# A change to a kernel

A Trainium2 kernel in raw Bass. Each change is traced through the code before it is run; then its result is given, and at the end why.

## The inputs

From the reference program:

~~~python
D_MODEL = 1024
BATCH = 1
SEQ = 256
DEPTH = 2
D_MIX = D_MODEL
HEAD_DIM = 64
A_HEADS = 6
A_DIM = A_HEADS * HEAD_DIM
IDX_HEADS = 4
IDX_DIM = 64
TOPK_MAX = 256
Q_BLOCK = 128
B_HEADS = 6
B_DK = 64
B_DV = 64
B_DIM = B_HEADS * B_DV
HGRN_CHUNK = 64
C_GROUPS = 4
C_DIM = D_MIX - A_DIM - B_DIM
C_GROUP_DIM = C_DIM // C_GROUPS
C_CHUNK = 128
ROPE_THETA = 10000.0
F_DENSE = 2816
N_EXPERTS = 8
TOP_K = 2
F_EXPERT = 3584
N_DENSE = (DEPTH + 1) // 2
N_MOE = DEPTH // 2
EPS = 1e-6
IN_WIDTHS = (A_DIM, HEAD_DIM, HEAD_DIM, IDX_HEADS * IDX_DIM, IDX_DIM, IDX_HEADS, B_HEADS * B_DK, B_HEADS * B_DK, B_HEADS * B_DV, B_HEADS * B_DV, 2 * C_DIM)
IN_DIM = sum(IN_WIDTHS)
N_HEADS = 16
HEAD_DIM_2 = D_MODEL // N_HEADS
HD = N_HEADS * HEAD_DIM_2
ROT_DIM = HEAD_DIM_2 // 4
ROPE_THETA_2 = 500000.0
N_KV_GROUPS = 2
HEADS_PER_GROUP = N_HEADS // N_KV_GROUPS
CMP_LEN = 32
CMP_STRIDE = 16
CMP_HIDDEN = 256
SLC_LEN = 64
SLC_TOPK = 16
WIN = 512
D_FF = 2816
CONV_W = 3
RMS_EPS = 1e-6
def setup_inputs(seed=0):
    out = dict(first_inputs(seed))
    for name, value in second_inputs(seed + 1).items():
        if name != "x":
            out[name + "_2"] = value
    return out
def setup_inputs(seed=0):
    import zlib
    import numpy as np
    out = dict(_drawn_inputs(seed))
    spreads = {}
    factors = {'hgrn_out_norm': 5.776,
     'gmlp_vnorm_g': 6.969,
     'gmlp_vnorm_b': 5.397,
     'gmlp_b_s': 8.0,
     'a_norm_2': 4.771,
     'a_b_f_2': 2.905,
     'a_q_gain_2': 8.0,
     'a_k_gain_2': 7.431,
     'kv_norm_2': 8.0,
     'kc_pe_2': 8.0,
     'vc_pe_2': 62.87,
     'kc_gain_2': 22.422,
     'ks_gain_2': 8.0,
     'kw_gain_2': 8.0,
     'b_norm_2': 8.0,
     'b_b_gate_2': 47.689,
     'b_q_gain_2': 8.0,
     'f_norm_2': 2.732,
     'f_conv_b_2': 5.722}
    for name, (base, spread) in spreads.items():
        noise = np.random.default_rng([zlib.crc32(name.encode()), seed]).standard_normal(out[name].shape)
        drawn = base * np.exp(spread * noise) if base else spread * noise
        out[name] = __import__('jax').numpy.asarray(drawn.astype(out[name].dtype))
    for name, factor in factors.items():
        out[name] = (out[name] * factor).astype(out[name].dtype)
    return out
~~~

## The kernel

This version passes the check below. Parts that the changes do not touch are left out, as marked.

~~~python
from contextlib import ExitStack, contextmanager
import numpy as np
import concourse.bass as bass
from concourse import mybir
F32 = mybir.dt.float32
F32R = mybir.dt.float32r
I32 = mybir.dt.int32
U32 = mybir.dt.uint32
ALU = mybir.AluOpType
ACT = mybir.ActivationFunctionType
AX = mybir.AxisListType
P = 128
D = 1024
KC = D // P
T = 256
TB = T // P
HD = 64
EPS = 1e-6
NEG = -1e30
GONE = -3e38
# ... lines 21 to 25 left out
IN_DIM = 2884
F_DENSE = 2816
N_EXPERTS, F_EXPERT = 8, 3584
HEADS2 = 16
FA_DIM = 3 * D + HEADS2
N_CMP = 15
KV_DIM = 768
NSA_DIM = D + 3 * HEADS2
MOE_SLOTS = 6 * N_EXPERTS * F_EXPERT // 512
FG = 512
NT = FG // P
# ... lines 37 to 42 left out
C_ID = 0
# ... lines 44 to 84 left out
        self.parts, self.nth, self.first, self.last, self._at = [], [], [], [], []
        n = 0
        for kind, nh, W, turn in parts:
# ... lines 88 to 112 left out
    def got(self, sem, k=1):
        self.waited[sem] = self.waited.get(sem, 0) + k
        return self._value(self.waited[sem], sem)
    def sent(self, sem, k=1):
        self.signalled[sem] = self.signalled.get(sem, 0) + k
        return self._value(self.signalled[sem], sem)
    @contextmanager
    def loop(self, n, rates):
        before = (dict(self.waited), dict(self.signalled))
# ... lines 122 to 130 left out
def build(nc, a, consts, out):
    with ExitStack() as ctx:
        def semaphore(name):
            return ctx.enter_context(nc.semaphore(name))
# ... lines 135 to 157 left out
        gain_free = semaphore("gain_free")
# ... lines 159 to 163 left out
        cmp_free = semaphore("cmp_free")
        w_used = semaphore("w_used")
# ... lines 166 to 171 left out
        x_ready = semaphore("x_ready")
# ... lines 173 to 177 left out
        heads_tr = semaphore("heads_tr")
# ... lines 179 to 207 left out
        conv_tr = semaphore("conv_tr")
        conv_sb = semaphore("conv_sb")
        raw_tr = semaphore("raw_tr")
# ... lines 211 to 217 stand in the diff
        bgate_added = semaphore("bgate_added")
        gates_sig = semaphore("gates_sig")
        lin_evac = semaphore("lin_evac")
        rows_ready = semaphore("rows_ready")
# ... lines 222 to 230 left out
        heads_ready = semaphore("heads_ready")
# ... lines 232 to 244 left out
        dup_ready = semaphore("dup_ready")
        blk_lo = semaphore("blk_lo")
        cmp_out = semaphore("cmp_out")
        kc_normed = semaphore("kc_normed")
        dve_step = semaphore("dve_step")
# ... lines 250 to 253 left out
        ld_cmp = semaphore("ld_cmp")
        ld_gain = semaphore("ld_gain")
# ... lines 256 to 260 left out
        def sb(name, shape, dt=F32):
# ... lines 262 to 266 left out
        xT_hi = sb("xT_hi", [P, KC, T], F32R)
        xT_lo = sb("xT_lo", [P, KC, T], F32R)
        aT_hi = sb("aT_hi", [P, NT, T], F32R)
        aT_lo = sb("aT_lo", [P, NT, T], F32R)
        X = sb("X", [P, TB, D])
        Zf = sb("Z", [P, TB * FA_DIM])
        mix = sb("mix", [P, TB, D])
# ... lines 274 to 277 left out
        ps = ctx.enter_context(nc.psum_tensor("ps", [P, 8, 512], F32))
        ident = const[:, C_ID:C_ID + P]
        ones = const[:, C_M01 + P:C_M01 + 2 * P]
        def zrows(width):
            return Zf[:, 0:TB * width].rearrange("p (b n) -> p b n", b=TB)
        acc = Zf[:, 0:2048].rearrange("p (b n) -> p b n", b=TB)
        H = Zf[:, 2048:4096].rearrange("p (b n) -> p b n", b=TB)
# ... lines 285 to 298 left out
        rstd = sm(2)
        stat_a = sm(32)
        stat_b = sm(32)
        rowmax, negmax, rowsum, rinv = (sm(16, i=4) for _ in range(4))
        cos1, sin1 = sm(64, b=2), sm(64, b=2)
        cos2, sin2 = sm(16, b=2), sm(16, b=2)
        cosc, sinc = sm(8), sm(8)
# ... lines 306 to 327 left out
        ar = Cut(arena)
        mod = ar(3 * D, m=3)
        a1 = ar.at
        attP = ar(1024)
# ... lines 332 to 337 left out
        attP_b = ar(1024)
        idx_rel = ar(1024)
# ... lines 340 to 342 left out
        ar.at = a1
        h_QK = ar(1536)
        h_W = ar(1536, i=2)
        ar.at = a1 + 6144
# ... lines 347 to 357 left out
        ar.at = a1 + 3072
# ... lines 359 to 362 left out
        ar.at = 0
        kvT = ar(4 * T, n=4)
        kv_v = ar(512, b=2)
        kcT = ar(32, g=2)
        vcr = ar(128, rows=N_CMP, g=2)
        b2 = ar.at
        attP2 = ar(1024)
        attT2 = ar(1024)
        qa, ka = ar(TB * HEADS2 * 66, b=2), ar(TB * HEADS2 * 66, b=2)
        attP2b, attT2b = ar(1024), ar(1024)
# ... lines 373 to 380 stand in the diff
        convT = ar(44 * 4)
        conv_rows = ar(512, j=4)
# ... lines 383 to 408 stand in the diff
        both = [("heads", 4, 66, None)] * 2
        four = [("full", 4, (b + 1) * P, "only") for b in range(TB)]
        fa = Attention(both + both + four + both + four + both + four + four, count)
# ... lines 412 to 414 left out
        def twice(x, shape):
            return x.unsqueeze(2).to_broadcast(shape)
# ... lines 417 to 425 left out
        ar.at = a1
# ... lines 427 to 443 left out
        ksg, kwg, kcg = lp[:, 144:208], lp[:, 208:272], lp[:, 272:336]
        bgate = lp[:, 336:384]
        nqg = lp[:, 384:448]
        plan = []
        def rows(w, c0, nk, f0, nf):
# ... lines 449 to 457 left out
        def linears():
# ... lines 459 to 467 left out
            for n in "kv":
                w = a[f"{n}c_w1_2"]
                s[f"{n}c"] = [(8, 256, rows(w, 0, 8, 0, 256)), (8, 256, rows(w, 8, 8, 0, 256))]
            s["nsa_in"] = linear_slots(a["b_w_in_2"][0], NSA_DIM)
            s["nsa_out"] = linear_slots(a["b_w_out_2"][0], D)
            return s
# ... lines 474 to 480 stand in the diff
        def first_slot(i):
            return max(0, 6 * i - 2)
        def gate_slot(g):
            return max(0, 3 * g - 1)
        LEN, BASE = [], {}
# ... lines 486 to 495 left out
        def _(sp):
# ... lines 497 to 499 left out
            def load(src, nk, nf):
                nonlocal n
                r = n % RAW
                if n >= RAW:
                    sp.wait_ge(w_used, n - RAW + 1)
                dst = raw[:, r, 0:nk * nf].rearrange("p (k f) -> p k f", k=nk)
                sp.dma_start(dst, src).then_inc(raw_full[r], 16)
                n += 1
# ... lines 508 to 556 left out
        def _(pool):
            counts = Counts(pool)
            got, sent = counts.got, counts.sent
            def load(dst, src, sem, **how):
                pool.dma_start(dst, src, **how).then_inc(sem, 16)
# ... lines 562 to 567 left out
            def gain_row(src):
                pool.wait_ge(gain_free, got(gain_free))
                load(gain, src.partition_broadcast(P), ld_gain)
# ... lines 571 to 606 left out
            gain_row(a["a_norm_2"][0])
            def conv_params(l):
                pool.wait_ge(conv_free, got(conv_free))
                load(conv_rows[0:44, 0:3, :], a["f_conv_w_2"][l].rearrange("j (t p) -> t j p", p=P), ld_conv)
                load(conv_rows[0:44, 3, :], a["f_conv_b_2"][l].rearrange("(t p) -> t p", p=P), ld_conv)
# ... lines 612 to 623 stand in the diff
            counts = Counts(act)
            got, sent = counts.got, counts.sent
            n, stop = [0], [ROUTED]
            def split():
# ... lines 628 to 630 left out
                if k >= HI:
                    act.wait_ge(w_used, k - HI + 1)
                act.activation(w_hi[:, k % HI, 0:LEN[k]], raw[:, r, 0:LEN[k]], ACT.Copy).then_inc(w_hi_ready, 1)
                n[0] += 1
            def upto(k):
                while n[0] <= min(k, stop[0] - 1):
                    split()
            def linear(name):
                upto(BASE[name] + len(SL[name]) - 1 + HI - 1)
            def experts(to, base):
                def silu(i, k):
                    act.wait_ge(w_used, k + 1)
# ... lines 643 to 645 left out
                def act_high():
                    act.wait_ge(to.act_tr, got(to.act_tr))
                    act.activation(aT_hi[:, :, 0:P], ps[:, 2, :].rearrange("p (j t) -> p j t", j=NT),
                                   ACT.Copy).then_inc(to.act_hi, 1)
                def gathered_high(e):
                    x0 = e % 2 * P
                    act.wait_ge(to.gathered, got(to.gathered))
                    for k in range(2):
                        act.activation(xT_hi[:, 4 * k:4 * k + 4, x0:x0 + P],
                                       ps[:, 6 + k, :].rearrange("p (c t) -> p c t", c=4),
                                       ACT.Copy).then_inc(to.xg_hi_ready, 1)
                def back_columns():
                    act.wait_ge(to.back_tr, got(to.back_tr))
                    act.activation(backT, ps[:, 3, 0:T], ACT.Copy).then_inc(to.back_sb, 1)
                def expert_rows(k):
                    act.wait_ge(w_used, k + 1)
                    act.activation(e_out.rearrange("p (k n) -> p k n", k=2), ps[:, 4:6, :],
                                   ACT.Copy).then_inc(to.out_sb, 1)
# ... lines 664 to 679 left out
                upto(base + first_slot(len(GROUPS) - 1) + 5 + HI - 1)
                act_high()
# ... lines 682 to 693 stand in the diff
                    act.activation(H[:, b, :], src[:, b, :], ACT.Square, accum_out=sumsq[:, b:b + 1]).then_inc(sumsq_ready, 1)
            def root(x, times=1):
                for _ in range(times):
                    act.wait_ge(root_in, got(root_in))
                    act.activation(x, x, ACT.Sqrt).then_inc(root_out, 1)
            def norm():
                act.wait_ge(x_ready, got(x_ready))
                square_sums(X)
                root(rstd)
                to_columns()
            def attend(at, bufs, Ts, places_of, heads=()):
                heads = iter(heads)
                def exps(i):
                    _, nh, W = at.parts[i]
# ... lines 708 to 714 left out
                def copies(i):
                    kind, nh, W = at.parts[i]
# ... lines 717 to 730 left out
                def out_high(i):
                    act.wait_ge(att_out, at.scored(i))
                    o = at.outs(i) - 1
                    hi, _ = places_of(i)
# ... lines 735 to 744 left out
            def copy_heads(dst, banks, rows_):
                act.wait_ge(heads_tr, got(heads_tr))
                for k, (bank, w) in enumerate(banks):
                    act.activation(dst[0:rows_, 512 * k:512 * k + w], ps[0:rows_, bank, 0:w], ACT.Copy).then_inc(heads_sb, 1)
# ... lines 749 to 843 left out
            act.wait_ge(x_ready, got(x_ready))
# ... lines 845 to 849 left out
            for s in (sinc, cosc):
                act.activation(s[0:N_CMP, :], s[0:N_CMP, :], ACT.Sin).then_inc(sines, 1)
# ... lines 852 to 854 left out
            act.activation(stat_b, stat_b, ACT.Exp, scale=-1.0).then_inc(lf_exp, 1)
            act.wait_ge(lf_exp, sent(lf_exp))
            act.wait_ge(lf_one, got(lf_one))
            act.activation(stat_b, stat_b, ACT.Ln).then_inc(lf_ln, 1)
# ... lines 859 to 862 left out
            def conv_layer(name):
                act.wait_ge(conv_tr, got(conv_tr))
                act.activation(convT, ps[:, 7, 0:176], ACT.Copy).then_inc(conv_sb, 1)
                norm()
                dense(name, True)
# ... lines 868 to 899 stand in the diff
        @block.tensor
        def _(pe):
# ... lines 902 to 908 left out
                return [w[:, k % of, 0:LEN[k]].rearrange("p (k f) -> p k f", k=nk)
                        for w, of in ((w_hi, HI), (w_lo, RAW))]
            def three(out_, lh, ll, rh, rl, start, stop):
# ... lines 912 to 918 stand in the diff
                while i < len(slots):
                    nk, nf, _ = slots[i]
                    per = KC // nk
                    if gi >= 2:
                        pe.wait_ge(lin_evac, got(lin_evac))
                    for part in range(per):
                        hi, lo = slot(nk)
                        for k in range(nk):
                            c = part * nk + k
                            for b in range(blocks):
                                if cond:
                                    xh, xl = (x[:, c // 2, c % 2 * P:c % 2 * P + P] for x in (xT_hi, xT_lo))
                                else:
                                    xh, xl = (x[:, c, b * P:(b + 1) * P] for x in (xT_hi, xT_lo))
# ... lines 933 to 947 stand in the diff
            def attend(at, bufs, Ts, ops):
                def transposed(i):
                    kind, nh, W = at.parts[i]
# ... lines 951 to 970 left out
                def scores(i):
                    q, k, _, heads = ops[i]
                    _, nh, W = at.parts[i]
# ... lines 974 to 982 left out
                def sums(i):
                    v = ops[i][2]
                    _, nh, W = at.parts[i]
# ... lines 986 to 1012 left out
            def dense():
                def hidden(g, m):
                    hi, lo = slot(KC)
# ... lines 1016 to 1119 left out
            for l in range(2):
# ... lines 1121 to 1132 left out
                for b in range(TB):
                    W = (b + 1) * P
# ... lines 1135 to 1161 left out
                def products(level):
                    W = h_W[:, level % 2, :]
# ... lines 1164 to 1251 left out
            pe.wait_ge(heads_ready, got(heads_ready))
# ... lines 1253 to 1264 left out
            def conv_layer(l):
                pe.wait_ge(ld_conv, 32 * (l + 1))
                for j in range(4):
                    last = pe.transpose(ps[:, 7, j * 44:(j + 1) * 44], conv_rows[0:44, j, :], ident[0:44, 0:44])
                last.then_inc(conv_tr, 1)
                pe.wait_ge(conv_sb, got(conv_sb))
                to_columns(H)
                dense()
# ... lines 1273 to 1325 stand in the diff
            def nsa_blocks(hb, copied):
                g = hb // 2
                qT = nqT[hb % 2]
# ... lines 1329 to 1342 left out
        def _(dve):
# ... lines 1344 to 1347 left out
            def split():
                k = n[0]
                dve.wait_ge(w_hi_ready, got(w_hi_ready))
                dve.tensor_tensor(w_lo[:, k % RAW, 0:LEN[k]], raw[:, k % RAW, 0:LEN[k]],
                                  w_hi[:, k % HI, 0:LEN[k]].bitcast(F32), ALU.subtract).then_inc(w_lo_ready, 1)
                n[0] += 1
            def upto(k):
                while n[0] <= min(k, stop[0] - 1):
                    split()
            def step(ins):
                ins.then_inc(dve_step, 1)
                dve.wait_ge(dve_step, sent(dve_step))
            def tt(o, x, y, op):
                step(dve.tensor_tensor(o, x, y, op))
            def ts(o, x, s1, op0, s2=None, op1=None):
                if op1 is None:
                    step(dve.tensor_scalar(o, x, s1, None, op0))
                else:
# ... lines 1366 to 1372 stand in the diff
                    nk, nf, _ = slots[i]
                    per = KC // nk
# ... lines 1375 to 1394 stand in the diff
                dve.wait_ge(sumsq_ready, got(sumsq_ready, 2))
                gains[0] += 16
                dve.wait_ge(ld_gain, gains[0])
                inv_root(rstd, sumsq, D)
                scale = gain
                if adaptive:
                    stt(mod[:, 1, :], mod[:, 1, :], 1.0, gain, ALU.add, ALU.mult)
                    scale = mod[:, 1, :]
                for b in range(TB):
                    stt(H[:, b, :], X[:, b, :], rstd[:, b:b + 1], scale, ALU.mult, ALU.mult)
                    if adaptive:
                        tt(H[:, b, :], H[:, b, :], mod[:, 0, :], ALU.add)
# ... lines 1407 to 1414 stand in the diff
                    dve.wait_ge(lin_evac, sent(lin_evac))
                return evac
            def into_residual(gate):
                def evac(gi, bank, f, nf):
# ... lines 1419 to 1424 left out
                    beat().then_inc(lin_evac, 1)
                    dve.wait_ge(lin_evac, sent(lin_evac))
                return evac
            mods = [0]
            def ada(name):
# ... lines 1430 to 1432 left out
                cb = condT.unsqueeze(2).to_broadcast([P, KC, P])
                dve.tensor_tensor(xT_lo[:, 0:4, :].rearrange("p a (b m) -> p (a b) m", b=2), cb, xT_hi[:, 0:4, :].rearrange("p a (b m) -> p (a b) m", b=2).bitcast(F32), ALU.subtract).then_inc(cond_cols, 1)
# ... lines 1435 to 1438 left out
                def evac(gi, bank, f, nf):
                    dve.tensor_tensor(flat[:, f:f + nf], flat[:, f:f + nf], ps[:, bank, 0:nf], ALU.add).then_inc(lin_evac, 1)
                    dve.wait_ge(lin_evac, sent(lin_evac))
                linear(name, evac)
            def beat():
                return dve.tensor_copy(tick[:, 1:2], tick[:, 0:1])
# ... lines 1445 to 1457 left out
            def rope(x, nh, half, cos, sin, tmp, rows_=P):
                x1, x2 = x[:, :, 0:half], x[:, :, half:2 * half]
                cb = cos.unsqueeze(1).to_broadcast([rows_, nh, half])
                sb_ = sin.unsqueeze(1).to_broadcast([rows_, nh, half])
                t = [m[:, 0:nh * half].rearrange("p (h d) -> p h d", h=nh) for m in tmp]
                for o, x_, y in ((t[0], x1, cb), (t[1], x2, sb_), (t[2], x2, cb), (t[3], x1, sb_)):
                    dve.tensor_tensor(o, x_, y, ALU.mult).then_inc(dve_step, 1)
                dve.wait_ge(dve_step, sent(dve_step, 4))
                tt(x1, t[0], t[1], ALU.subtract)
                tt(x2, t[2], t[3], ALU.add)
            def attend(at, bufs, places_of, ops):
                def maxima(i):
                    _, nh, W = at.parts[i]
# ... lines 1471 to 1475 left out
                    for h in range(nh):
                        dve.tensor_tensor_reduce(
                            out=bufs[s % 3][:, h * 256:h * 256 + W],
                            in0=ps[:, 4 * (1 - s % 2) + h % 2, (h // 2) * 256:(h // 2) * 256 + W], in1=mask,
                            scale=HD ** -0.5, scalar=GONE, op0=ALU.add, op1=ALU.max,
# ... lines 1481 to 1625 left out
            def head_norm(dst, src, nh, g, rows_=P, sq=None):
                x = src
                t = sq[0:rows_, 0:nh * HD].rearrange("p (h d) -> p h d", h=nh)
                tt(t, x, x, ALU.mult)
                step(dve.tensor_reduce(stat_a[0:rows_, 0:nh], t, AX.X, ALU.add))
                inv_root(stat_a[0:rows_, 0:nh], stat_a[0:rows_, 0:nh], HD)
                tt(dst, x, stat_a[0:rows_, 0:nh].unsqueeze(2).to_broadcast([rows_, nh, HD]), ALU.mult)
                tt(dst, dst, g[0:rows_, :].unsqueeze(1).to_broadcast([rows_, nh, HD]), ALU.mult)
# ... lines 1634 to 1647 left out
            for l in range(2):
                ada(f"ada{l}0")
                beat().then_inc(x_ready, 1)
# ... lines 1651 to 1657 stand in the diff
                             cos1[:, b, :], sin1[:, b, :], rope_t)
                for i, col in enumerate((AK, IK)):
                    step(dve.tensor_copy(k_twice[:, i], twice(z[:, :, col:col + HD], [P, TB, 2, HD])))
                dve.tensor_scalar(iw_half, z[:, :, IW:IW + IDX_HEADS], IDX_HEADS ** -0.5, None, ALU.mult).then_inc(heads_ready, 1)
                dve.wait_ge(heads_ready, sent(heads_ready))
                for b in range(TB):
                    W = (b + 1) * P
# ... lines 1665 to 1854 left out
                beat().then_inc(gain_free, 1)
                dve.wait_ge(gain_free, sent(gain_free))
            beat().then_inc(x_ready, 1)
            dve.wait_ge(x_ready, sent(x_ready))
            dve.wait_ge(sumsq_ready, got(sumsq_ready, 2))
            gains[0] += 16
            dve.wait_ge(ld_gain, gains[0])
# ... lines 1862 to 1864 left out
            beat().then_inc(gain_free, 1)
            dve.wait_ge(gain_free, sent(gain_free))
# ... lines 1867 to 1871 left out
            for b in range(TB):
                angles(posf[:, b:b + 1], inv2, 8, sin2[:, b, :], cos2[:, b, :])
            angles(posf[0:N_CMP, 2:3], inv2[0:N_CMP, :], 8, sinc[0:N_CMP, :], cosc[0:N_CMP, :])
            beat().then_inc(angles_ready, 1)
            dve.wait_ge(angles_ready, sent(angles_ready))
            beat().then_inc(x_ready, 1)
# ... lines 1878 to 1884 stand in the diff
            log_sigmoid(fa_logf, fa_logf, lf_t)
            beat().then_inc(fa_logf_ready, 1)
            dve.wait_ge(fa_logf_ready, sent(fa_logf_ready))
            for src0, dst, g in ((0, qa, qg), (D, ka, kg)):
# ... lines 1889 to 1903 left out
            beat().then_inc(heads_ready, 1)
            dve.wait_ge(heads_ready, sent(heads_ready))
# ... lines 1906 to 1911 left out
            beat().then_inc(gain_free, 1)
            dve.wait_ge(gain_free, sent(gain_free))
            linear("fa_out", into_residual(False))
            def conv_layer(name):
                beat().then_inc(x_ready, 1)
                dve.wait_ge(x_ready, sent(x_ready))
# ... lines 1918 to 1922 left out
                beat().then_inc(gain_free, 1)
                dve.wait_ge(gain_free, sent(gain_free))
            conv_layer("conv0")
            beat().then_inc(cmp_free, 1)
# ... lines 1927 to 1996 stand in the diff
            def gates_of(b, hb, kind):
                return z[:, b, D + kind * HEADS2 + 4 * hb:D + kind * HEADS2 + 4 * hb + 4]
# ... lines 1999 to 2010 left out
            beat().then_inc(gain_free, 1)
            dve.wait_ge(gain_free, sent(gain_free))
# ... lines 2013 to 2037 left out
~~~

## The check

Each version is built for the chip and then run in the instruction-level simulator with its race detector on. The run must end, and the outputs must be finite and agree with the reference within bounds. A version can fail by a data race, a semaphore race, a deadlock, NaN or inf, wrong values, a read of memory that it has not written, or a refusal by the build. The simulator fills memory that was never written with NaN and refuses most reads of bytes that still belong to an earlier tile.

## Change 1, to the kernel above

~~~diff
--- before.py
+++ after.py
@@ -211,7 +211,6 @@
         raw_sb = semaphore("raw_sb")
         blk_ready = semaphore("blk_ready")
         blk_hi = semaphore("blk_hi")
-        hid_done = semaphore("hid_done")
         hid_sb = semaphore("hid_sb")
         kc_tr = semaphore("kc_tr")
         kc_sb = semaphore("kc_sb")
@@ -373,8 +372,8 @@
         fa_sq = ar(1024)
         qTb, kTb = ([Zf[:, b * FA_DIM + 1024 * i:b * FA_DIM + 1024 * (i + 1)] for i in range(2)] for b in range(2))
         ar.at = b2 + 2048
-        nq_sq = ar(1024)
-        nrope = [ar(256) for _ in range(4)]
+        attP2d = ar(1024)
+        ar(1024)
         nqT = [ar(512), ar(512)]
         attP2c, attT2c = ar(1024), ar(1024)
         ar.at = b2
@@ -383,26 +382,32 @@
         cgate = ar(1024)
         cval = ar(1024)
         ar.at = b2
-        rawdup = ar(512, b=2)
-        rawT = ar(512)
-        pe_rows = ar(128, rows=16)
-        peT = ar(16)
-        blk32 = ar(480, l=16)
-        hidT = ar(60, c=2)
-        w2c = ar(256)
+        rawdup = [ar(512, b=2) for _ in range(2)]
+        rawT = [ar(512) for _ in range(2)]
+        pe_rows = [ar(128, rows=16) for _ in range(2)]
+        peT = [ar(16) for _ in range(2)]
+        blk32 = [ar(480, l=16) for _ in range(2)]
+        hidT = [ar(60, c=2) for _ in range(2)]
+        w2c = [ar(128) for _ in range(2)]
         kc_n = ar(128, rows=N_CMP, g=2)
         kc_t = ar(128, rows=N_CMP, g=2)
-        kv_sq = ar(512)
+        kv_sq = ar(512, i=2, b=2, h=2)
         crope = [ar(16, rows=N_CMP) for _ in range(4)]
-        krope = [ar(32) for _ in range(4)]
+        krope = [ar(32, b=2, h=2) for _ in range(4)]
         ks_twice = ar(1024, i=2, b=2, g=2, s=2)
         kc_twice = ar(256, rows=N_CMP, g=2, s=2)
+        nrope = [ar(256, b=2, h=HEADS2) for _ in range(4)]
+        zk = Zf[:, 0:TB * KV_DIM].rearrange("p (b n) -> p b n", b=TB)
+        zn = Zf[:, TB * KV_DIM:TB * (KV_DIM + NSA_DIM)].rearrange("p (b n) -> p b n", b=TB)
+        gain_n = Zf[:, 5120:6144]
+        blk_hl = [[x[:, 2 * i:2 * i + 2, :].rearrange("p a t -> p (a t)")[:, 0:480] for x in (aT_hi, aT_lo)]
+                  for i in range(2)]
         def pairs_of(bank):
             return ps[:, bank:bank + 2, :].rearrange("p k n -> p (k n)")[:, 0:768]
         def halves(x, level):
             v = x.rearrange("p (n two m) -> p n two m", two=2, m=1 << level)
             return v[:, :, 0, :], v[:, :, 1, :]
-        att_bufs, fa_bufs, nsa_bufs = (attP, idx_rel, attP_b), (attP2, fa_sq, attP2b), (attP2, nq_sq, attP2c)
+        att_bufs, fa_bufs, nsa_bufs = (attP, idx_rel, attP_b), (attP2, fa_sq, attP2b), (attP2, attP2d, attP2c)
         att_T, fa_T, nsa_T = (attT, attT_b), (attT2, attT2b), (attT2, attT2c)
         count = {"all": 0, "scored": 0, "outs": 0}
         dsa = [Attention([("full", nh, (b + 1) * P, "only") for b in range(TB) for nh in (4, 2)], count) for _ in range(2)]
@@ -474,7 +479,7 @@
         SL = linears()
         N_GROUPS = F_DENSE // DG
         ORDER = ["ada00", "in0", "out0", "ada01", "ffn0", "ada10", "in1", "out1", "ada11", "over", "moe",
-                 "fa_in", "fa_out", "conv0", "kv", "kc", "vc", "nsa_in", "nsa_out", "conv1"]
+                 "fa_in", "fa_out", "conv0", "kv", "nsa_in", "kc", "vc", "nsa_out", "conv1"]
         E_GROUPS = F_EXPERT // FG
         GROUPS = [(e, g) for e in range(N_EXPERTS) for g in range(E_GROUPS)]
         LAST = len(GROUPS) - 1
@@ -612,12 +617,12 @@
                 gain_row(a["f_norm_2"][l])
             conv_params(0)
             gain_row(a["kv_norm_2"])
-            for n in "kv":
-                pool.wait_ge(cmp_free, got(cmp_free))
-                load(pe_rows, a[f"{n}c_pe_2"].rearrange("(l s) d -> l (s d)", s=2), ld_cmp)
-                load(w2c[:, 0:128].rearrange("p (c n) -> p c n", c=2),
+            load(gain_n, a["b_norm_2"][0].partition_broadcast(P), ld_gain)
+            pool.wait_ge(cmp_free, got(cmp_free))
+            for i, n in enumerate("kv"):
+                load(pe_rows[i], a[f"{n}c_pe_2"].rearrange("(l s) d -> l (s d)", s=2), ld_cmp)
+                load(w2c[i].rearrange("p (c n) -> p c n", c=2),
                      a[f"{n}c_w2_2"].rearrange("(c p) n -> p c n", p=P), ld_cmp)
-            gain_row(a["b_norm_2"][0])
             conv_params(1)
         @block.scalar
         def _(act):
@@ -682,12 +687,12 @@
                 k = base + MOE_SLOTS - 1
                 upto(k + HI - 1)
                 expert_rows(k)
-            def to_columns(first=0):
+            def to_columns(first=0, bank=0):
                 for k in range(first // 2, 4):
                     c = max(first, 2 * k)
                     act.wait_ge(tr_psum, got(tr_psum))
                     act.activation(xT_hi[:, c:2 * k + 2, :],
-                                   ps[:, k, :].rearrange("p (k t) -> p k t", k=2)[:, c - 2 * k:2, :],
+                                   ps[:, bank + k, :].rearrange("p (k t) -> p k t", k=2)[:, c - 2 * k:2, :],
                                    ACT.Copy).then_inc(xT_hi_ready, 1)
             def square_sums(src):
                 for b in range(TB):
@@ -868,32 +873,33 @@
             conv_layer("conv0")
             norm()
             linear("kv")
-            root(stat_a[:, 0:2], 4)
-            copy_heads(kvT.rearrange("p n t -> p (n t)"), [(0, 512), (1, 512)], P)
-            for n_ in "kv":
+            to_columns(bank=4)
+            root(stat_a[:, 0:8])
+            upto(BASE["nsa_in"] + 3)
+            for i in range(2):
                 act.wait_ge(raw_tr, got(raw_tr))
-                act.activation(rawT, ps[:, 2, :], ACT.Copy).then_inc(raw_sb, 1)
-                act.activation(peT, ps[:, 3, 0:16], ACT.Copy).then_inc(raw_sb, 1)
+                act.activation(rawT[i], ps[:, 4 + i, :], ACT.Copy).then_inc(raw_sb, 1)
+                act.activation(peT[i], ps[:, 6 + i, 0:16], ACT.Copy).then_inc(raw_sb, 1)
+            upto(BASE["nsa_in"] + 4)
+            copy_heads(kvT.rearrange("p n t -> p (n t)"), [(4, 512), (5, 512)], P)
+            for i in range(2):
                 act.wait_ge(blk_ready, got(blk_ready))
-                act.activation(xT_hi[:, 0:2, :].rearrange("p a t -> p (a t)")[:, 0:480],
-                                         blk32.rearrange("p l n -> p (l n)"), ACT.Copy).then_inc(blk_hi, 1)
-                linear(f"{n_}c")
-                act.wait_ge(hid_done, got(hid_done))
-                for c in range(2):
-                    ins = act.activation(hidT[:, c, :], ps[:, 4 + c, 0:2 * N_CMP], ACT.Gelu_apprx_tanh)
-                ins.then_inc(hid_sb, 1)
-                if n_ == "k":
-                    root(stat_a[0:N_CMP, 0:2])
-                    act.wait_ge(kc_tr, got(kc_tr))
-                    act.activation(kcT[:, :, 0:N_CMP],
-                                             ps[:, 7, 0:32].rearrange("p (g n) -> p g n", g=2)[:, :, 0:N_CMP],
-                                             ACT.Copy).then_inc(kc_sb, 1)
-            norm()
+                act.activation(blk_hl[i][0], blk32[i].rearrange("p l n -> p (l n)"), ACT.Copy).then_inc(blk_hi, 1)
             linear("nsa_in")
             act.wait_ge(bgate_added, got(bgate_added))
-            z = zrows(NSA_DIM)
-            act.activation(z[:, :, D:NSA_DIM], z[:, :, D:NSA_DIM], ACT.Sigmoid).then_inc(gates_sig, 1)
-            root(stat_a[:, 0:16], 2)
+            act.activation(zn[:, :, D:NSA_DIM], zn[:, :, D:NSA_DIM], ACT.Sigmoid).then_inc(gates_sig, 1)
+            linear("kc")
+            root(stat_a)
+            for i in range(2):
+                act.wait_ge(w_used, BASE["kc"] + 2 * i + 2)
+                for c in range(2):
+                    ins = act.activation(hidT[i][:, c, :], ps[:, (6, 4)[i] + c, 0:2 * N_CMP], ACT.Gelu_apprx_tanh)
+                ins.then_inc(hid_sb, 1)
+            linear("vc")
+            root(stat_b[0:N_CMP, 0:2])
+            act.wait_ge(kc_tr, got(kc_tr))
+            act.activation(kcT[:, :, 0:N_CMP], ps[:, 1, 0:32].rearrange("p (g n) -> p g n", g=2)[:, :, 0:N_CMP],
+                           ACT.Copy).then_inc(kc_sb, 1)
             attend(nsa, nsa_bufs, nsa_T, nsa_places, [(nqT[0], None), (nqT[1], None), (nqT[0], 7), (nqT[1], 14)])
             linear("nsa_out")
             conv_layer("conv1")
@@ -912,7 +918,7 @@
                 pe.matmul(out_, lh, rh, start=start, stop=False)
                 pe.matmul(out_, lh, rl, start=False, stop=False)
                 return pe.matmul(out_, ll, rh, start=False, stop=stop)
-            def linear(name, blocks=TB, cond=False):
+            def linear(name, blocks=TB, cond=False, between={}):
                 f = gi = 0
                 slots = SL[name]
                 i = 0
@@ -933,15 +939,17 @@
                                 last = three(ps[:, 2 * (gi % 2) + b, 0:nf], xh, xl, hi[:, k, :], lo[:, k, :],
                                              c == 0, c == KC - 1)
                         last.then_inc(w_used, 1)
+                    if gi in between:
+                        between[gi]()
                     i += per
                     gi += 1
                 got(lin_evac, min(2, gi))
-            def to_columns(src, first=0):
+            def to_columns(src, first=0, bank=0):
                 pe.wait_ge(rows_ready, got(rows_ready))
                 for k in range(first // 2, 4):
                     for c in range(max(first, 2 * k), 2 * k + 2):
                         for b in range(TB):
-                            last = pe.transpose(ps[:, k, (c % 2) * T + b * P:(c % 2) * T + (b + 1) * P],
+                            last = pe.transpose(ps[:, bank + k, (c % 2) * T + b * P:(c % 2) * T + (b + 1) * P],
                                                 src[:, b, c * P:(c + 1) * P], ident)
                     last.then_inc(tr_psum, 1)
                 pe.wait_ge(xT_ready, got(xT_ready, 4 - first // 2))
@@ -1273,53 +1281,53 @@
             conv_layer(0)
             to_columns(H)
             linear("kv")
-            z = zrows(KV_DIM)
-            pe.wait_ge(heads_ready, got(heads_ready))
-            for i in range(4):
-                for b in range(TB):
-                    last = pe.transpose(ps[:, i // 2, (i % 2) * T + b * P:(i % 2) * T + (b + 1) * P],
-                                        ks_twice[:, i // 2, b, i % 2].rearrange("p s d -> p (s d)"), ident)
-            last.then_inc(heads_tr, 1)
+            to_columns(H, bank=4)
+            def raw_columns():
+                pe.wait_ge(dup_ready, got(dup_ready))
+                pe.wait_ge(ld_cmp, 64)
+                for i in range(2):
+                    for g in range(2):
+                        for b in range(TB):
+                            pe.transpose(ps[:, 4 + i, g * T + b * P:g * T + (b + 1) * P],
+                                         rawdup[i][:, b, g * P:(g + 1) * P], ident)
+                    pe.transpose(ps[:, 6 + i, 0:16], pe_rows[i], ident[0:16, 0:16]).then_inc(raw_tr, 1)
+            def key_columns():
+                pe.wait_ge(heads_ready, got(heads_ready))
+                pe.wait_ge(raw_sb, got(raw_sb, 4))
+                for i in range(4):
+                    for b in range(TB):
+                        last = pe.transpose(ps[:, 4 + i // 2, (i % 2) * T + b * P:(i % 2) * T + (b + 1) * P],
+                                            ks_twice[:, i // 2, b, i % 2].rearrange("p s d -> p (s d)"), ident)
+                last.then_inc(heads_tr, 1)
+            linear("nsa_in", between={0: raw_columns, 1: key_columns})
+            z = zn
             pe.wait_ge(heads_sb, got(heads_sb, 2))
-            for i, name in enumerate("kv"):
-                pe.wait_ge(dup_ready, got(dup_ready))
-                for g in range(2):
-                    for b in range(TB):
-                        pe.transpose(ps[:, 2, g * T + b * P:g * T + (b + 1) * P], rawdup[:, b, g * P:(g + 1) * P], ident)
-                pe.wait_ge(ld_cmp, 32 * (i + 1))
-                pe.transpose(ps[:, 3, 0:16], pe_rows, ident[0:16, 0:16]).then_inc(raw_tr, 1)
+            for i in range(2):
                 pe.wait_ge(blk_lo, got(blk_lo))
-                bh, bl = (x[:, 0:2, :].rearrange("p a t -> p (a t)")[:, 0:480].rearrange("p (l n) -> p l n", l=16)
-                          for x in (xT_hi, xT_lo))
+                bh, bl = (x.rearrange("p (l n) -> p l n", l=16) for x in blk_hl[i])
                 for part in range(2):
                     hi, lo = slot(8)
                     for c in range(2):
                         for k in range(8):
                             lpair = 8 * part + k
-                            last = three(ps[:, 4 + c, 0:2 * N_CMP], hi[:, k, c * P:(c + 1) * P],
+                            last = three(ps[:, (6, 4)[i] + c, 0:2 * N_CMP], hi[:, k, c * P:(c + 1) * P],
                                          lo[:, k, c * P:(c + 1) * P], bh[:, lpair, :], bl[:, lpair, :],
                                          lpair == 0, lpair == 15)
-                    if part == 0:
-                        last.then_inc(w_used, 1)
-                last.then_inc(hid_done, 1)
+                    last.then_inc(w_used, 1)
+            pe.wait_ge(lin_evac, got(lin_evac, 0))
+            for i in range(2):
                 pe.wait_ge(hid_sb, got(hid_sb))
                 for g in range(2):
                     for c in range(2):
-                        last = pe.matmul(ps[0:N_CMP, 6, g * HD:(g + 1) * HD], hidT[:, c, g * N_CMP:(g + 1) * N_CMP],
-                                         w2c[:, c * HD:(c + 1) * HD], start=c == 0, stop=c == 1)
-                        if g == c == 0:
-                            last.then_inc(w_used, 1)
+                        last = pe.matmul(ps[0:N_CMP, 2 * i, g * HD:(g + 1) * HD], hidT[i][:, c, g * N_CMP:(g + 1) * N_CMP],
+                                         w2c[i][:, c * HD:(c + 1) * HD], start=c == 0, stop=c == 1)
                 last.then_inc(cmp_out, 1)
-                if name == "k":
-                    pe.wait_ge(kc_normed, got(kc_normed))
-                    for g in range(2):
-                        last = pe.transpose(ps[:, 7, g * 16:g * 16 + N_CMP],
-                                            kc_twice[:, g].rearrange("p s d -> p (s d)"), ident[0:N_CMP, 0:N_CMP])
-                    last.then_inc(kc_tr, 1)
-                    pe.wait_ge(kc_sb, got(kc_sb))
-            to_columns(H)
-            linear("nsa_in")
-            z = zrows(NSA_DIM)
+            pe.wait_ge(kc_normed, got(kc_normed))
+            for g in range(2):
+                last = pe.transpose(ps[:, 1, g * 16:g * 16 + N_CMP],
+                                    kc_twice[:, g].rearrange("p s d -> p (s d)"), ident[0:N_CMP, 0:N_CMP])
+            last.then_inc(kc_tr, 1)
+            pe.wait_ge(kc_sb, got(kc_sb))
             pe.wait_ge(heads_ready, got(heads_ready))
             def nsa_rows(hb):
                 return [lambda h, b: z[:, b, (2 * hb + h) * P:(2 * hb + h + 1) * P]]
@@ -1366,7 +1374,7 @@
                     step(dve.tensor_scalar(o, x, s1, s2, op0, op1))
             def stt(o, x, s, y, op0, op1):
                 step(dve.scalar_tensor_tensor(o, x, s, y, op0, op1))
-            def linear(name, evac):
+            def linear(name, evac, between={}):
                 f = gi = i = 0
                 slots = SL[name]
                 while i < len(slots):
@@ -1375,20 +1383,24 @@
                     upto(BASE[name] + i + per - 1 + 2)
                     dve.wait_ge(w_used, BASE[name] + i + per)
                     evac(gi, 2 * (gi % 2), f, nf)
+                    if gi in between:
+                        between[gi]()
                     f += nf
                     i += per
                     gi += 1
-            def to_columns(first=0):
+            def to_columns(first=0, bank=0):
                 for k in range(first // 2, 4):
                     c = max(first, 2 * k)
                     dve.wait_ge(xT_hi_ready, got(xT_hi_ready))
                     dve.tensor_tensor(xT_lo[:, c:2 * k + 2, :],
-                                      ps[:, k, :].rearrange("p (k t) -> p k t", k=2)[:, c - 2 * k:2, :],
+                                      ps[:, bank + k, :].rearrange("p (k t) -> p k t", k=2)[:, c - 2 * k:2, :],
                                       xT_hi[:, c:2 * k + 2, :].bitcast(F32), ALU.subtract).then_inc(xT_ready, 1)
-            def inv_root(o, x, width):
+            def inv_root(o, x, width, overlapped=None):
                 ts(o, x, 1.0 / width, ALU.mult, EPS, ALU.add)
                 dve.reciprocal(o, o).then_inc(root_in, 1)
                 dve.wait_ge(root_in, sent(root_in))
+                if overlapped:
+                    overlapped()
                 dve.wait_ge(root_out, got(root_out))
             gains = [0]
             def norm(adaptive):
@@ -1407,8 +1419,7 @@
                 beat().then_inc(rows_ready, 1)
                 dve.wait_ge(rows_ready, sent(rows_ready))
                 to_columns()
-            def into_rows(width):
-                z = zrows(width)
+            def into_rows(z):
                 def evac(gi, bank, f, nf):
                     step(dve.tensor_copy(z[:, 0, f:f + nf], ps[:, bank, 0:nf]))
                     dve.tensor_copy(z[:, 1, f:f + nf], ps[:, bank + 1, 0:nf]).then_inc(lin_evac, 1)
@@ -1651,7 +1662,7 @@
                 dve.wait_ge(x_ready, sent(x_ready))
                 norm(True)
                 z = zrows(IN_DIM)
-                linear(f"in{l}", into_rows(IN_DIM))
+                linear(f"in{l}", into_rows(zrows(IN_DIM)))
                 for b in range(TB):
                     for c0, nh in ((AQ, 7), (IQ, 5)):
                         rope(z[:, b, c0:c0 + nh * HD].rearrange("p (h d) -> p h d", h=nh), nh, 32,
@@ -1878,7 +1889,7 @@
             dve.wait_ge(x_ready, sent(x_ready))
             dve.wait_ge(sines, got(sines, 4))
             norm(False)
-            linear("fa_in", into_rows(FA_DIM))
+            linear("fa_in", into_rows(zrows(FA_DIM)))
             z = zrows(FA_DIM)
             tt(fa_logf, z[:, :, 3 * D:FA_DIM], bf_b.unsqueeze(1).to_broadcast([P, TB, HEADS2]), ALU.add)
             lf_t = stat_b.rearrange("p (b h) -> p b h", b=2)
@@ -1927,70 +1938,95 @@
             dve.wait_ge(cmp_free, sent(cmp_free))
             beat().then_inc(x_ready, 1)
             dve.wait_ge(x_ready, sent(x_ready))
+            gains[0] += 16
             norm(False)
-            linear("kv", into_rows(KV_DIM))
-            z = zrows(KV_DIM)
-            for i, (c0, g) in enumerate(((256, ksg), (512, kwg))):
-                for b in range(TB):
-                    x = z[:, b, c0:c0 + P].rearrange("p (h d) -> p h d", h=2)
-                    head_norm(x, x, 2, g, sq=kv_sq)
-                    rope(x, 2, 8, cos2[:, b, :], sin2[:, b, :], krope)
-                    step(dve.tensor_copy(ks_twice[:, i, b], twice(x, [P, 2, 2, HD])))
+            for b in range(TB):
+                stt(H[:, b, :], X[:, b, :], rstd[:, b:b + 1], gain_n, ALU.mult, ALU.mult)
+            beat().then_inc(rows_ready, 1)
+            dve.wait_ge(rows_ready, sent(rows_ready))
+            linear("kv", into_rows(zk))
+            to_columns(bank=4)
+            def blocked_rows(x, h):
+                return x.rearrange("p b (h d) -> p b h d", h=h)
+            def rope_of(x, cos, sin, tmp):
+                shape = [P, TB, x.shape[2], 8]
+                cb, sb_ = (y.unsqueeze(2).to_broadcast(shape) for y in (cos, sin))
+                x1, x2 = x[:, :, :, 0:8], x[:, :, :, 8:16]
+                for o, x_, y in ((tmp[0], x1, cb), (tmp[1], x2, sb_), (tmp[2], x2, cb), (tmp[3], x1, sb_)):
+                    dve.tensor_tensor(o, x_, y, ALU.mult).then_inc(dve_step, 1)
+                dve.wait_ge(dve_step, sent(dve_step, 4))
+                tt(x1, tmp[0], tmp[1], ALU.subtract)
+                tt(x2, tmp[2], tmp[3], ALU.add)
+            for i in range(2):
+                for side in range(2):
+                    step(dve.tensor_copy(
+                        rawdup[i].rearrange("p b (g s d) -> p b g s d", g=2, s=2)[:, :, :, side, :],
+                        blocked_rows(zk[:, :, i * P:(i + 1) * P], 2)))
+            beat().then_inc(dup_ready, 1)
+            dve.wait_ge(dup_ready, sent(dup_ready))
+            keys = [blocked_rows(zk[:, :, c0:c0 + P], 2) for c0 in (256, 512)]
+            for i, x in enumerate(keys):
+                tt(kv_sq[:, i], x, x, ALU.mult)
+            step(dve.tensor_reduce(stat_a[:, 0:8], kv_sq.rearrange("p i b h d -> p (i b h) d"), AX.X, ALU.add))
+            def values():
+                for kind, c0 in enumerate((384, 640)):
+                    step(dve.tensor_copy(kv_v[:, :, kind * P:(kind + 1) * P], zk[:, :, c0:c0 + P]))
+            inv_root(stat_a[:, 0:8], stat_a[:, 0:8], HD, values)
+            for i, (x, g) in enumerate(zip(keys, (ksg, kwg))):
+                scale = stat_a[:, 4 * i:4 * i + 4].rearrange("p (b h) -> p b h", b=TB)
+                tt(x, x, scale.unsqueeze(3).to_broadcast([P, TB, 2, HD]), ALU.mult)
+                tt(x, x, g.unsqueeze(1).unsqueeze(1).to_broadcast([P, TB, 2, HD]), ALU.mult)
+                rope_of(x, cos2, sin2, krope)
+                for side in range(2):
+                    step(dve.tensor_copy(ks_twice[:, i, :, :, side, :], x))
             beat().then_inc(heads_ready, 1)
             dve.wait_ge(heads_ready, sent(heads_ready))
-            for kind, c0 in enumerate((384, 640)):
-                step(dve.tensor_copy(kv_v[:, :, kind * P:(kind + 1) * P], z[:, :, c0:c0 + P]))
-            for i, name in enumerate("kv"):
-                for g in range(2):
-                    for s in range(2):
-                        step(dve.tensor_copy(rawdup[:, :, g * P + s * HD:g * P + (s + 1) * HD],
-                                           z[:, :, i * P + g * HD:i * P + (g + 1) * HD]))
-                beat().then_inc(dup_ready, 1)
-                dve.wait_ge(dup_ready, sent(dup_ready))
-                dve.wait_ge(raw_sb, got(raw_sb, 2))
-                for s in range(2):
-                    part = slice(s * HD, (s + 1) * HD)
-                    for g in range(2):
-                        src = rawT[part, g * T:(g + 1) * T].rearrange("p (n l s) -> p s l n", l=8, s=2)[:, s, :, :]
+            def blocks():
+                dve.wait_ge(raw_sb, got(raw_sb, 4))
+                for i in range(2):
+                    for side in range(2):
+                        part = slice(side * HD, (side + 1) * HD)
+                        src = rawT[i][part, :].rearrange("p (g n l s) -> p s l g n", g=2, l=8, s=2)[:, side]
                         for half in range(2):
-                            o = blk32[part, 8 * half:8 * half + 8, g * N_CMP:(g + 1) * N_CMP]
-                            tt(o, src[:, :, half:half + N_CMP],
-                               peT[part, 8 * half:8 * half + 8].unsqueeze(2).to_broadcast([HD, 8, N_CMP]), ALU.add)
-                beat().then_inc(blk_ready, 1)
-                dve.wait_ge(blk_ready, sent(blk_ready))
-                dve.wait_ge(blk_hi, got(blk_hi))
-                bh, bl = (x[:, 0:2, :].rearrange("p a t -> p (a t)")[:, 0:480] for x in (xT_hi, xT_lo))
-                dve.tensor_tensor(bl, blk32.rearrange("p l n -> p (l n)"), bh.bitcast(F32), ALU.subtract).then_inc(blk_lo, 1)
-                dve.wait_ge(blk_lo, sent(blk_lo))
-                upto(BASE[f"{name}c"] + 1 + 2)
-                dve.wait_ge(w_used, BASE[f"{name}c"] + 2)
+                            o = blk32[i][part, 8 * half:8 * half + 8, :].rearrange("p l (g n) -> p l g n", g=2)
+                            w = peT[i][part, 8 * half:8 * half + 8].unsqueeze(2).unsqueeze(2)
+                            tt(o, src[:, :, :, half:half + N_CMP], w.to_broadcast([HD, 8, 2, N_CMP]), ALU.add)
+                    beat().then_inc(blk_ready, 1)
+                    dve.wait_ge(blk_ready, sent(blk_ready))
+                for i in range(2):
+                    dve.wait_ge(blk_hi, got(blk_hi))
+                    dve.tensor_tensor(blk_hl[i][1], blk32[i].rearrange("p l n -> p (l n)"),
+                                      blk_hl[i][0].bitcast(F32), ALU.subtract).then_inc(blk_lo, 1)
+            linear("nsa_in", into_rows(zn), between={0: blocks})
+            z = zn
+            dve.tensor_tensor(z[:, :, D:NSA_DIM], z[:, :, D:NSA_DIM], bgate.unsqueeze(1).to_broadcast([P, TB, 3 * HEADS2]), ALU.add).then_inc(bgate_added, 1)
+            q = blocked_rows(z[:, :, 0:D], HEADS2)
+            tt(mix[:, :, :], z[:, :, 0:D], z[:, :, 0:D], ALU.mult)
+            step(dve.tensor_reduce(stat_a, mix[:, :, :].rearrange("p b (h d) -> p (b h) d", d=HD), AX.X, ALU.add))
+            upto(BASE["vc"] + 1)
+            inv_root(stat_a, stat_a, HD)
+            for b in range(TB):
+                scale = stat_a[:, HEADS2 * b:HEADS2 * b + HEADS2]
+                tt(q[:, b], q[:, b], scale.unsqueeze(2).to_broadcast([P, HEADS2, HD]), ALU.mult)
+                tt(q[:, b], q[:, b], nqg.unsqueeze(1).to_broadcast([P, HEADS2, HD]), ALU.mult)
+            rope_of(q, cos2, sin2, nrope)
+            upto(BASE["vc"] + 1 + 2)
+            dve.wait_ge(cmp_out, got(cmp_out))
+            o6 = [ps[0:N_CMP, 2 * i, 0:P].rearrange("p (g d) -> p g d", g=2) for i in range(2)]
+            step(dve.tensor_copy(kc_n, o6[0]))
+            tt(kc_t, kc_n, kc_n, ALU.mult)
+            stat_c = stat_b[0:N_CMP, 0:2]
+            step(dve.tensor_reduce(stat_c, kc_t, AX.X, ALU.add))
+            def values_compressed():
                 dve.wait_ge(cmp_out, got(cmp_out))
-                o6 = ps[0:N_CMP, 6, 0:P].rearrange("p (g d) -> p g d", g=2)
-                if name == "k":
-                    step(dve.tensor_copy(kc_n, o6))
-                    head_norm(kc_n, kc_n, 2, kcg, N_CMP, kc_t.rearrange("p g d -> p (g d)"))
-                    rope(kc_n, 2, 8, cosc[0:N_CMP, :], sinc[0:N_CMP, :], crope, N_CMP)
-                    step(dve.tensor_copy(kc_twice, twice(kc_n, [N_CMP, 2, 2, HD])))
-                    beat().then_inc(kc_normed, 1)
-                    dve.wait_ge(kc_normed, sent(kc_normed))
-                    dve.wait_ge(kc_sb, got(kc_sb))
-                    beat().then_inc(cmp_free, 1)
-                    dve.wait_ge(cmp_free, sent(cmp_free))
-                else:
-                    step(dve.tensor_copy(vcr, o6))
-            beat().then_inc(gain_free, 1)
-            dve.wait_ge(gain_free, sent(gain_free))
-            beat().then_inc(x_ready, 1)
-            dve.wait_ge(x_ready, sent(x_ready))
-            norm(False)
-            linear("nsa_in", into_rows(NSA_DIM))
-            z = zrows(NSA_DIM)
-            dve.tensor_tensor(z[:, :, D:NSA_DIM], z[:, :, D:NSA_DIM], bgate.unsqueeze(1).to_broadcast([P, TB, 3 * HEADS2]), ALU.add).then_inc(bgate_added, 1)
-            dve.wait_ge(bgate_added, sent(bgate_added))
-            for b in range(TB):
-                x = z[:, b, 0:D].rearrange("p (h d) -> p h d", h=HEADS2)
-                head_norm(x, x, HEADS2, nqg, sq=nq_sq)
-                rope(x, HEADS2, 8, cos2[:, b, :], sin2[:, b, :], nrope)
+                step(dve.tensor_copy(vcr, o6[1]))
+            inv_root(stat_c, stat_c, HD, values_compressed)
+            tt(kc_n, kc_n, stat_c.unsqueeze(2).to_broadcast([N_CMP, 2, HD]), ALU.mult)
+            tt(kc_n, kc_n, kcg[0:N_CMP, :].unsqueeze(1).to_broadcast([N_CMP, 2, HD]), ALU.mult)
+            rope(kc_n, 2, 8, cosc[0:N_CMP, :], sinc[0:N_CMP, :], crope, N_CMP)
+            step(dve.tensor_copy(kc_twice, twice(kc_n, [N_CMP, 2, 2, HD])))
+            beat().then_inc(kc_normed, 1)
+            dve.wait_ge(kc_normed, sent(kc_normed))
             beat().then_inc(heads_ready, 1)
             dve.wait_ge(heads_ready, sent(heads_ready))
             dve.wait_ge(gates_sig, got(gates_sig))
~~~

### Trace

1. Hunks in order.
 - `hid_done` goes.
 - `nq_sq` becomes `attP2d`; `ar(1024)` fills the old `nrope` space.
 - Compression buffers are doubled; `zk`, `zn`, `gain_n`, `blk_hl` are views of Zf and aT.
 - ORDER puts `nsa_in` before `kc`, `vc`.
 - Pool: one `cmp_free` wait, four `ld_cmp` loads, `gain_n` loaded on `ld_gain`.
 - ACT, PE, DVE: `to_columns` takes a bank; `linear` takes `between` (PE, DVE); the second norm goes; compression runs inside and after `nsa_in`, on banks 4-7, then 0-2.
 - `into_rows` takes a view.

2. Zf. Its width is 2*3088 = 6176. `zk` is 0:1536, `zn` 1536:3680, `H` 2048:4096, `gain_n` 5120:6144. Does `zn` destroy H? DVE evacuates `nsa_in` group 0 only after `w_used`, and PE issued those matmuls after transposing H and waiting `xT_ready`. H is dead by then. `zk` does not reach H.

3. Second write of H: PE may still be reading the first H? `norm(False)` ends in `to_columns()`, which waits `xT_hi_ready` four times; ACT raises each after `tr_psum`. All transposes are finished before the new `stt`. `rows_ready` is raised twice and waited twice. `rstd` is untouched between.

4. Gains. Pool issues kv_norm after conv0's `gain_free`, then `gain_n`. DVE adds 16, and `norm` adds 16 more, so the wait covers both DMAs; no partial count is relied on. One `gain_free` and one `gain_row` disappear together, so `conv_params(1)` waits for the one after attention. Could conv_rows (b2+176 to b2+688) land early on `rawdup`? It waits `conv_free`, whose raise is left out; attP2 at b2 had the same conflict in the old attention, so the old code already needed that raise after the attention.

5. Arena, in words from b2: rawdup 0-1024, rawT 2048, pe_rows 2304, peT 2336, blk32 3296, hidT 3416, w2c 3672, kc_n 3800, kc_t 3928, kv_sq 4440, crope 4504, krope 4632, ks_twice 5656, kc_twice 5912, nrope 6936. The FA layout already exceeds that (2048 + 4224 + 2048). nqT[0] is 4096-4608, nqT[1] 4608-5120, attP2c 5120-6144. DVE no longer waits `kc_sb`; can it overwrite `kc_twice` through attP2c? `maxima` reads scores PE makes after the `kc_twice` transposes and after PE's own `kc_sb` wait. That chain orders it.

6. kv to nsa_in on PE. `linear` does not wait for its last two evacuations. Does group 0 of nsa_in overwrite banks 0-1 unread? Between them PE waits for four `xT_ready` increments in `to_columns(H, bank=4)`, and DVE reaches that only after every kv evac. xT_hi is rewritten by ACT after `tr_psum`, raised behind the kv matmuls; the Trainium skill's TensorE page states that matmuls complete in program order.

7. Slots. Let N = BASE["nsa_in"]. HI is not printed; DVE's `+ 2` against ACT's `HI - 1` needs HI of at least 3. Take 3, and five slots (2, 2, 1). After kv, ACT and DVE have N+1. PE runs N, N+1, then `raw_columns`, waiting `dup_ready` and `ld_cmp` 64 (four loads of 16). DVE raises `dup_ready`, then reduces and waits for a root; ACT, past to_columns, serves `root(stat_a[:, 0:8])` first. ACT then splits N+2 (w_used >= N) and N+3 (w_used >= N+1), both met by group 0. No cycle here.

8. DVE `linear("nsa_in")` group 0: `upto(N+3)`, met; evac; `blocks` waits `raw_sb` 4. ACT copies after `raw_tr` 1 and 2, four increments. PE group 1 uses N+2, N+3, already low-split, then `key_columns` waits `heads_ready` 1 (raised before the linear) and `raw_sb` 4. ACT splits N+4 (w_used >= N+2), then `copy_heads`, then two `blk_ready`. DVE raises both before waiting `blk_hi`. Group 1 on DVE asks `upto(N+5)`: ACT's `linear("nsa_in")` goes to N+6, needing w_used N+4, which group 1 gave. Group 2 waits one `lin_evac`, already sent. With one slot per group (five groups), the waits are earlier and still met.

9. Later: PE's kc slots N+5, N+6 have low parts from DVE's `upto(N+6)`. ACT passes `bgate_added` (DVE raises it just after the linear), then splits through kc+3 (w_used kc+1). DVE's `upto(BASE["vc"] + 1)` is kc+3, before its root request; ACT then serves `root(stat_a)`. vc can therefore run, and Gelu waits kc+2 and kc+4, both reached since each part now increments `w_used`. The last `upto(vc+3)` is met by ACT's `linear("vc")` before `root(stat_b...)`. Root order matches on both engines: rstd, eight keys, 32 query sums, two compressed.

10. Banks. raw uses 4-7 after `xT_ready`; keys reuse 4-5 after `raw_sb`; hidden k uses 6-7 (pe columns read), hidden v 4-5 after `heads_sb` 2. `w_used` sits on the last matmul, so replacing `hid_done` by it still signals completion. cmp outputs use 0 and 2 after `got(lin_evac, 0)`, which waits for every evac. DVE reads bank 0 while PE writes 2: different banks. Bank 1 gets the kc transpose after `kc_normed`, and nothing reads it but ACT.

11. Did blk_hl clobber inputs? It lies in aT, 480 of 512 columns per pair, unused until conv1's dense; xT stays whole for nsa_in. `blk_lo` has no DVE wait, but only PE reads aT_lo next.

12. Shapes. rawT: 512 = g2 * n16 * l8 * s2; the slice is [64, 8, 2, 15], three free dims, matching `o` and the broadcast. Token 16n + 2l + s is as before. rawdup side copies give [P, 2, 2, 64]. krope 32 = 2*2*8, nrope 256 = 2*16*8, kv_sq 512 = 2*2*2*64. The vector pages name three 3-D patterns for tensor_tensor, and the SBUF page counts partitions apart from the step pairs, so three free dims fit.

13. Dropped DVE wait on `bgate_added`: the next DVE work touches only columns 0:D; the gates are read after `gates_sig`. `values()` and `values_compressed` do not touch the statistic ACT is rooting. `mix` as scratch was last read for out1, whose evacs DVE waited on. `kv_v` and `vcr` are written before the second `heads_ready`, which PE waits.

14. No fault found. Riskiest is banks 0-3 between kv, nsa_in and the compressed outputs; PE's `xT_ready` wait and `pe.wait_ge(lin_evac, got(lin_evac, 0))` close it. Remaining doubt lies in unseen HI, RAW and `conv_free`. The version is expected to pass.

Verdict before the run: it passes the check (chance of passing: 84 in 100).

### Result

The version passed the check.

## Why change 1 passed

A near version failed with a data race:

~~~text
PsumBankConflict: PSUM bank conflict (core 0): Activation READ(ps) and the earlier PE WRITE(ps) both use PSUM bank 7, partitions 0-31, and nothing orders them: the earlier instruction is PE instruction #9901 and engine Activation is only synchronized with PE instructions through #9896.
Prior Instruction I-21923 :  PE Matmult out=[dt.float32@ps_set+3600:[[4096, 128], [1, 16]]] in=[dt.float32@const_set:[[3176, 16], [1, 16]], dt.float32@arena_set+3872:[[11520, 16], [1, 128]]] start_tensor_calc=True stop_tensor_calc=True is_transpose=True tile_size=(32, 128) tile_position=(0, 0)  update:S[raw_tr]++1
[cut]
~~~

From that version to this one (the hunks that bear on the fault; 5 others are left out):

~~~diff
--- before.py
+++ after.py
@@ -876,8 +876,10 @@
             to_columns(bank=4)
             root(stat_a[:, 0:8])
+            upto(BASE["nsa_in"] + 3)
             for i in range(2):
                 act.wait_ge(raw_tr, got(raw_tr))
                 act.activation(rawT[i], ps[:, 4 + i, :], ACT.Copy).then_inc(raw_sb, 1)
-                act.activation(peT[i], ps[:, 7, 16 * i:16 * i + 16], ACT.Copy).then_inc(raw_sb, 1)
+                act.activation(peT[i], ps[:, 6 + i, 0:16], ACT.Copy).then_inc(raw_sb, 1)
+            upto(BASE["nsa_in"] + 4)
             copy_heads(kvT.rearrange("p n t -> p (n t)"), [(4, 512), (5, 512)], P)
             for i in range(2):
@@ -1289,5 +1291,5 @@
                             pe.transpose(ps[:, 4 + i, g * T + b * P:g * T + (b + 1) * P],
                                          rawdup[i][:, b, g * P:(g + 1) * P], ident)
-                    pe.transpose(ps[:, 7, 16 * i:16 * i + 16], pe_rows[i], ident[0:16, 0:16]).then_inc(raw_tr, 1)
+                    pe.transpose(ps[:, 6 + i, 0:16], pe_rows[i], ident[0:16, 0:16]).then_inc(raw_tr, 1)
             def key_columns():
                 pe.wait_ge(heads_ready, got(heads_ready))
~~~

The easiest place to break is the pair of compression transposes, which PE writes while ACT is still copying the first pair. PE raises `raw_tr` after each trip and goes on without waiting for ACT. PE waits on `raw_sb`, with count 4, only in `key_columns`. So on trip 0 ACT may read while PE already writes trip 1.

The line that keeps this right is `pe.transpose(ps[:, 6 + i, 0:16], pe_rows[i], ident[0:16, 0:16]).then_inc(raw_tr, 1)`, with ACT reading `ps[:, 6 + i, 0:16]`. ACT reads banks 4 and 6 while PE writes 5 and 7. The `raw_sb` wait then frees 4 and 5 for the keys and 6 and 7 for the hidden sums of the `k` side.

The near version put both position transposes in bank 7, at `16 * i`. Its message names PE #9901, writing `ps_set+3600`, which is 7*512 + 16, so the i = 1 transpose. ACT was synchronized through #9896; the four bank-5 transposes lie between, so #9896 is the first `raw_tr` transpose. The columns differed, but the rule, given by the message and the Trainium skill's PSUM page, goes by bank and 32-partition quadrant. That page reports wrong data and an error for such a collision on trn2; this version was not run there.

The trace in hindsight. The bank count in step 10 carried the forecast, but it only said "raw uses 4-7 after `xT_ready`" and how those banks are later reused. It did not test ACT's trip-0 reads against PE's trip-1 writes, which is the near version's fault; step 14 called banks 0-3 riskiest. Recounted: Zf 6176, `zn` ending at 3680, the compression buffers ending 6936 words past `b2`, 7*512 + 16 = 3600.

Steps 7 to 9 assumed HI of 3 and slots of (2, 2, 1); step 4 leaned on an unprinted `conv_free` raise, and step 13 on the unprinted last reader of `mix`. The pass settles these doubts for the simulator only.

To carry over. When a loop unrolled over two buffers lets PE run into trip 1 while another engine evacuates trip 0, check that the trips use different PSUM banks, not merely different columns of one bank.
